# A change to a kernel

A Trainium2 kernel in raw Bass. Each change is traced through the code before it is run; then its result is given, and at the end why.

## The inputs

From the reference program:

~~~python
D_MODEL = 1024
BATCH = 1
SEQ = 1024
DEPTH = 1
DEC_BATCH = 8
DEC_SEQ = 4
PAST_LEN = 1024
PAGE_SIZE = 128
A_HEADS = 8
A_HEAD_DIM = 64
A_ROT_DIM = A_HEAD_DIM // 4
A_PATTERNS = ((128, 1), (512, 4), (2048, 16))
A_MAX_WINDOW = 2048
A_WIDTH = A_HEADS * A_HEAD_DIM
B_HEADS = 8
B_NOPE_DIM = 64
B_ROPE_DIM = 32
B_V_DIM = 64
B_Q_LORA = 384
B_KV_LORA = 256
D_FF = 4 * D_MODEL
PLE_DIM = 256
ROPE_THETA = 500000.0
RMS_EPS = 1e-6
Q_BLOCK = 128
IN_SPLITS = (A_WIDTH, A_WIDTH, A_WIDTH, B_Q_LORA, B_KV_LORA, B_ROPE_DIM, D_MODEL, D_MODEL)
D_IN = sum(IN_SPLITS)
kernel_name = 'hybrid_dilated_mla_decoder_step'
_drawn_inputs = setup_inputs
def setup_inputs(seed: int = 0) -> dict:
    key = jax.random.key(seed)
    ks = jax.random.split(key, 26)
    n_pages = PAST_LEN // PAGE_SIZE
    n_used = DEC_BATCH * n_pages
    n_phys = (5 * n_used + 3) // 4
    wb = min(A_MAX_WINDOW, PAST_LEN)
    f32 = jnp.float32
    def nrm(k, shape, scale=1.0):
        return jax.random.normal(k, shape, f32) * scale
    def gain(k, shape):
        return 1.0 + 0.05 * jax.random.normal(k, shape, f32)
    page_table = jax.random.permutation(ks[6], n_phys)[:n_used].reshape(DEC_BATCH, n_pages).astype(jnp.int32)
    return {
        'x_prompt': nrm(ks[0], (BATCH, SEQ, D_MODEL)),
        'x_sample': nrm(ks[1], (DEC_BATCH, DEC_SEQ, D_MODEL)),
        'cache_win_k': nrm(ks[2], (DEPTH, DEC_BATCH, wb, A_HEADS, A_HEAD_DIM)),
        'cache_win_v': nrm(ks[3], (DEPTH, DEC_BATCH, wb, A_HEADS, A_HEAD_DIM)),
        'cache_ckv': nrm(ks[4], (DEPTH, n_phys, PAGE_SIZE, B_KV_LORA)),
        'cache_kpe': nrm(ks[5], (DEPTH, n_phys, PAGE_SIZE, B_ROPE_DIM)),
        'page_table': page_table,
        'p_prompt': nrm(ks[7], (DEPTH, BATCH, SEQ, PLE_DIM)),
        'p_sample': nrm(ks[8], (DEPTH, DEC_BATCH, DEC_SEQ, PLE_DIM)),
        'g_mix': gain(ks[9], (DEPTH, D_MODEL)),
        'w_in': nrm(ks[10], (DEPTH, D_MODEL, D_IN), D_MODEL ** -0.5),
        'g_q': gain(ks[11], (DEPTH, B_Q_LORA)),
        'w_uq': nrm(ks[12], (DEPTH, B_Q_LORA, B_HEADS * (B_NOPE_DIM + B_ROPE_DIM)), B_Q_LORA ** -0.5),
        'g_kv': gain(ks[13], (DEPTH, B_KV_LORA)),
        'w_uk': nrm(ks[14], (DEPTH, B_KV_LORA, B_HEADS, B_NOPE_DIM), B_KV_LORA ** -0.5),
        'w_uv': nrm(ks[15], (DEPTH, B_KV_LORA, B_HEADS, B_V_DIM), B_KV_LORA ** -0.5),
        'w_oa': nrm(ks[16], (DEPTH, A_WIDTH, D_MODEL), A_WIDTH ** -0.5),
        'w_ob': nrm(ks[17], (DEPTH, B_HEADS * B_V_DIM, D_MODEL), (B_HEADS * B_V_DIM) ** -0.5),
        'w_o': nrm(ks[18], (DEPTH, D_MODEL, D_MODEL), D_MODEL ** -0.5),
        'g_ffn': gain(ks[19], (DEPTH, D_MODEL)),
        'w_up': nrm(ks[20], (DEPTH, D_MODEL, D_FF), D_MODEL ** -0.5),
        'w_down': nrm(ks[21], (DEPTH, D_FF, D_MODEL), D_FF ** -0.5),
        'g_ple': gain(ks[22], (DEPTH, D_MODEL)),
        'w_ple_gate': nrm(ks[23], (DEPTH, D_MODEL, D_MODEL), D_MODEL ** -0.5),
        'w_ple': nrm(ks[24], (DEPTH, PLE_DIM, D_MODEL), PLE_DIM ** -0.5),
        'g_final': gain(ks[25], (D_MODEL,)),
    }
def setup_inputs(seed=0):
    import zlib
    import numpy as np
    out = dict(_drawn_inputs(seed))
    spreads = {}
    factors = {'cache_kpe': 3.624, 'g_q': 8.0, 'g_ple': 22.136}
    for name, (base, spread) in spreads.items():
        noise = np.random.default_rng([zlib.crc32(name.encode()), seed]).standard_normal(out[name].shape)
        drawn = base * np.exp(spread * noise) if base else spread * noise
        out[name] = __import__('jax').numpy.asarray(drawn.astype(out[name].dtype))
    for name, factor in factors.items():
        out[name] = (out[name] * factor).astype(out[name].dtype)
    return out
~~~

## The kernel

This version passes the check below. Parts that the changes do not touch are left out, as marked.

~~~python
import itertools
from contextlib import ExitStack
import numpy as np
import concourse.bass as bass
from concourse import mybir
F32 = mybir.dt.float32
F32R = mybir.dt.float32r
I32 = mybir.dt.int32
ALU = mybir.AluOpType
ACT = mybir.ActivationFunctionType
P = 128
D = 1024
# ... lines 13 to 20 left out
KD = D // P
# ... lines 22 to 190 left out
    half = g.nhalf[:out.shape[0], :].to_broadcast(list(out.shape))
    pool.tensor_tensor(out, out, half, ALU.pow).then_inc(done, 1)
def project_natural(g):
# ... lines 194 to 248 left out
    def low_part(eng, b, ks):
        n = BLK_COLS[b][1]
        return eng.tensor_tensor(w_lo[:, b % 2, ks, :n], w_st[:, ks, :n], w_hi[:, b % 2, ks, :n].bitcast(F32), ALU.subtract)
    halves = (slice(0, KD // 2), slice(KD // 2, KD))
    parts_to = lambda b: b + 2
    with nc.Block() as block:
# ... lines 255 to 326 left out
        def _(pool):
            for n in range(2 * NT):
# ... lines 329 to 331 left out
                pool.tensor_tensor(g.h_lo[where], hg[:, n % 2, :, :ROWS[t]], g.h_hi[where].bitcast(F32),
                                   ALU.subtract).then_inc(lo_done, 1)
# ... lines 334 to 552 left out
def rotate(dve, x, half, cos, sin, ra, rb, heads, step, at, done, turn):
# ... lines 554 to 563 left out
    dve.tensor_tensor(x1, ra[:, 0], rb[:, 0], ALU.subtract).then_inc(step, 1)
# ... lines 565 to 585 left out
def in_pairs(eng, n, body, peel=True):
# ... lines 587 to 634 left out
    before = lambda n, odd: len(range(odd, n, 2))
# ... lines 636 to 894 left out
def project_latents(g):
# ... lines 896 to 916 left out
    with nc.Block() as block:
# ... lines 918 to 924 left out
        def _(pool):
            pool.memset(q_nat[:, :, :].rearrange("p b (a e) -> p b a e", e=QW)[:, :, :, BH:P], 0.0).then_inc(clear, 1)
            for t in range(NT):
# ... lines 928 to 931 left out
                pool.tensor_tensor(cq_lo[:, t % 2, :, :r], cq_x[:, t % 2, :, :r], cq_hi[:, t % 2, :, :r].bitcast(F32),
                                   ALU.subtract).then_inc(cq_lo_s, 1)
                if t < NT - 1:
                    toks = slice(t * P, t * P + r)
                    pool.wait_ge(ck_hi_s, t + 1)
                    pool.tensor_tensor(ckv_lo[:, :, toks], g.ckv_t[:, :, toks], ckv_hi[:, :, toks].bitcast(F32),
                                       ALU.subtract).then_inc(ck_lo_s, 1)
# ... lines 939 to 944 left out
                if t < NT - 1:
# ... lines 946 to 949 left out
                    pool.tensor_tensor(lo[part], w[part], hi[part].bitcast(F32), ALU.subtract).then_inc(w_lo_s, 1)
# ... lines 951 to 1114 left out
        def _(dve):
            def low_query_weights(k):
                dve.wait_ge(uq_hi_s, k + 1)
                dve.tensor_tensor(uq_lo[:, k, :], g.w_uq_sb[:, k, :], uq_hi[:, k, :].bitcast(F32), ALU.subtract).then_inc(uq_lo_s, 1)
# ... lines 1119 to 1137 left out
            def rotate_queries(t):
# ... lines 1139 to 1150 left out
                dve.tensor_tensor(x1, ra[:r, 0], rb[:r, 0], ALU.subtract).then_inc(l_step, 1)
# ... lines 1152 to 1185 left out
def attend_latent(g, ahead):
# ... lines 1187 to 1215 left out
    with nc.Block() as block:
# ... lines 1217 to 1269 left out
        def _(dve):
# ... lines 1271 to 1289 left out
            def take(s):
# ... lines 1291 to 1296 left out
                dve.tensor_tensor(g.o_lo[place], src, g.o_hi[place].bitcast(F32), ALU.subtract).then_inc(o_got, 1)
# ... lines 1298 to 1361 left out
def attend_window(g, window):
# ... lines 1363 to 1374 left out
    late_hi_s = sem("late_hi")
# ... lines 1376 to 1382 left out
    with nc.Block() as block:
# ... lines 1384 to 1470 left out
        def _(dve):
# ... lines 1472 to 1486 left out
            def take(n):
# ... lines 1488 to 1493 left out
                dve.tensor_tensor(place(g.o_lo), src, place(g.o_hi).bitcast(F32), ALU.subtract).then_inc(o_got, 1)
# ... lines 1495 to 1497 left out
            for s in range(N):
                if s == N // 2:
                    late = (slice(None), slice(0, H // 2), slice(SEQ, T))
                    dve.tensor_copy(g.o_hi[late], g.o_late[:, :, :]).then_inc(late_hi_s, 1)
                    dve.wait_ge(late_hi_s, 1)
                    dve.tensor_tensor(g.o_lo[late], g.o_late[:, :, :], g.o_hi[late].bitcast(F32), ALU.subtract)
# ... lines 1504 to 1531 left out
    x, half = divmod(m, 2)
# ... lines 1533 to 1585 left out
def attend_latent_sample(g, ahead, window):
# ... lines 1587 to 1626 left out
        x, half = divmod(job, 2)
# ... lines 1628 to 1636 left out
        half = (odd - probs_at[b]) % 2
# ... lines 1638 to 1642 left out
    with nc.Block() as block:
# ... lines 1644 to 1813 left out
        def _(dve):
# ... lines 1815 to 1820 left out
                                         accum_out=top[:, b, 0:1]).then_inc(s_got, 1)
            def invert(b):
                dve.wait_ge(e_done, b + 1)
                dve.reciprocal(top[:, b, 3:4], top[:, b, 2:3]).then_inc(inv_done, 1)
            def take_new(b):
                dve.wait_ge(pt_full, b + 1)
                dve.tensor_copy(prob_t[:TDEC, NPAGE, :], g.bank[:TDEC, 2, P:2 * P]).then_inc(new_got, 1)
            def take_values(b):
                dve.wait_ge(o_full, b + 1)
                dve.wait_ge(inv_done, b + 1)
                if b >= 1:
                    dve.wait_ge(ot_full, b)
                dve.tensor_scalar(o_nat[:, :], g.bank[:, 7, :KL], top[:, b, 3:4], None, ALU.mult).then_inc(o_taken, 1)
            def take_result(b):
                dve.wait_ge(ot_full, b + 1)
                dve.tensor_copy(o_t[:, :, BATCH * b:BATCH * (b + 1), :].rearrange("p k s c -> p k (s c)"),
                                g.bank[:, 7, KL:].rearrange("p (k c) -> p k c", k=2)).then_inc(ot_got, 1)
            for s in batch(0):
                take_keys(dve.tensor_copy, dve, s, 1)
            dve.wait_ge(mask_in, 16 * BATCH)
            largest(0)
            take_keys(dve.tensor_copy, dve, 4, 1)
            take_keys(dve.tensor_copy, dve, 5, 1)
            invert(0)
            take_probs(dve.tensor_copy, dve, 0, 1)
            take_new(0)
            take_keys(dve.tensor_copy, dve, 6, 1)
            take_values(0)
            take_keys(dve.tensor_copy, dve, 7, 1)
            take_result(0)
            largest(1)
            for m in (1, 3):
                take_window(dve.tensor_copy, dve, m)
            invert(1)
            take_probs(dve.tensor_copy, dve, 1, 1)
            take_new(1)
            take_window(dve.tensor_copy, dve, 5)
            take_values(1)
            take_window(dve.tensor_copy, dve, 7)
            take_result(1)
            take_window(dve.tensor_copy, dve, 9)
            dve.wait_ge(uv_full, 1)
            for odd in range(2):
                lo = E * odd
                src = g.bank[lo:lo + E, odd, :P].rearrange("p (a c) -> p a c", a=4)
                place = (slice(lo, lo + E), slice(H // 2, H), slice(SEQ, T))
                dve.tensor_copy(g.o_hi[place], src).then_inc(o_hi_s, 1)
                dve.wait_ge(o_hi_s, odd + 1)
                dve.tensor_tensor(g.o_lo[place], src, g.o_hi[place].bitcast(F32), ALU.subtract)
            for m in (11, 13, 15):
                take_window(dve.tensor_copy, dve, m)
HALF = T // 2
CW = HALF // 2
NP = FF // (2 * P)
Q = 4 * P
PRODUCTS = ("p1", "p2", "p6", "p5", "p7", "p3", "p4")
DOWN = ("d0", "d1", "d2", "d3")
# ... lines 1878 to 1883 stand in the diff
Y_ACT, Y_DVE = (0, 2, 3, 5, 7), (1, 4, 6, 8)
C_NAMES = ("c11", "c12", "c21", "c22")
QUADS = {True: ("c22", "c21", "c12", "c11"), False: ("c11", "c22", "c21", "c12")}
COPIES = {True: ("c11", "c12", "c22", "c21"), False: ("c11", "c21", "c22")}
TAKES = {True: ("c22+x", "c21+p3", "c22+p5", "c22f", "c21+p5", "c21f", "c12+x", "c12f", "c11+p2", "c11f"),
         False: ("c11+p2", "c11f", "c22+x", "c22f", "c21+z", "c21f", "c12f")}
SUMS = {True: ("t3", "t1", "t2", "t4"), False: ("t1", "t2", "t3", "t4")}
def program_of_products():
    order = [(0, name) for name in ("p1", "p7", "p6", "p3", "p5", "p4", "p2")]
    for i in range(1, LAST):
        order += [(i, name) for name in PRODUCTS[:2] + DOWN + PRODUCTS[2:]]
    order += [(LAST, name) for name in PRODUCTS[:2] + ("d0",) + PRODUCTS[2:]]
    return order + [(LAST, "d1"), (NP, "d0"), (LAST, "d2"), (NP, "d1"), (LAST, "d3"), (NP, "d2"), (NP, "d3")]
ORDER = program_of_products()
ENTRY = {key: n for n, key in enumerate(ORDER)}
ENDS = list(itertools.accumulate(6 if name in DOWN else 1 for _, name in ORDER))
DONE = dict(zip(ORDER, ENDS))
ENDS_OF_CHUNKS = 6 * sum(name in DOWN for _, name in ORDER)
CHUNK = dict(zip(ORDER, itertools.accumulate([0] + [6 if name in DOWN else 0 for _, name in ORDER[:-1]])))
def bank_of(i, name):
    if i == 0:
        return {"p1": 0, "p6": 0, "p4": 0, "p7": 2, "p3": 2, "p5": 4, "p2": 6}[name]
    x = 2 * (i % 2)
    return {"p1": x, "p6": x, "p7": x, "p4": x, "p2": 2 - x, "p5": 4, "p3": 4}[name]
def loads_of(n):
    if n >= 4:
        quad = "w21" if n == 4 else "w22"
        return [(i, quad) for i in range(NP)] + [(NP, "d2" if n == 4 else "d3")]
    j = n % 2
    own, downs = ("w11", "w12")[j], ("d0", "d2") if j == 0 else ("d1", "d3")
    keys = []
    for i in range(NP + 1):
        if i == NP:
            keys += [(NP, ("d0", "d1")[j])] if n >= 2 else []
        elif i % 2 == n // 2:
            keys.append((i, own))
        elif i:
            keys += [(i, name) for name in downs]
    return keys
QUAD = {key: (n, at) for n in range(6) for at, key in enumerate(loads_of(n))}
def takes_until(i, label):
    return sum(len(TAKES[j == 0]) for j in range(i)) + TAKES[i == 0].index(label) + 1
def copies_until(i, name):
    return sum(len(COPIES[j == 0]) for j in range(i)) + COPIES[i == 0].index(name) + 1
def quads_until(i, name):
    return 4 * i + QUADS[i == 0].index(name) + 1
def sums_until(i, name):
    return 4 * i + SUMS[i == 0].index(name) + 1
class Step:
    def __init__(self, g, kind, w, act, out=None, gain=None, per_unit=3):
        self.kind, self.w, self.act, self.out, self.gain, self.per_unit = kind, w, act, out, gain, per_unit
        self.prev = g.steps[-1] if g.steps else None
        self.unit, self.chunk, self.turn, self.part, self.square = g.units, g.chunks, g.turns, g.parts, 2 * NCH * KD
        g.steps.append(self)
        g.units += KD
        g.chunks += per_unit * KD
        g.turns += KD // 2 * (2 if kind == "merge" else 1)
        g.parts += NCH * KD if out else 0
def run_tail(g):
# ... lines 1943 to 1951 left out
    g.k_hi, g.k_lo, g.k_sum = [], [], []
# ... lines 1953 to 1978 left out
    g.wp_hi = room("w_ple_hi", [P, 2, D], F32R)
    g.wp = Room(nc, room.next)("w_ple_sb", [P, 2, D])
    g.wp_lo = room("w_ple_lo", [P, 2, D], F32R)
# ... lines 1982 to 1990 left out
    (g.hg_s, g.hi_s, g.lo_s, g.sq_s, g.acc_s, g.clear_s, g.x_in, g.sum_s, g.stat_s, g.mean_s, g.root_s,
     g.diag_s, g.bc_s, g.bc_got, g.p_in, g.wp_in, g.p_hi_s, g.p_lo_s, g.wp_lo_s, g.sig_s, g.px_s, g.pdone_s, g.y_full) = map(g.sem, (
         "t_hg", "t_hi", "t_lo", "t_sq", "t_acc", "t_clear", "t_x_in", "t_sum", "t_stat", "t_mean", "t_root",
         "t_diag", "t_bc", "t_bc_got", "t_p_in", "t_wp_in", "t_p_hi", "t_p_lo", "t_wp_lo", "t_sig", "t_px", "t_pdone", "t_y_full"))
    (g.k_sum_s, g.k_hi_s, g.k_lo_pool, g.k_lo_dve, g.late_hi_s, g.late_lo_dve, g.late_lo_pool) = map(g.sem, (
# ... lines 1996 to 2010 left out
    with nc.Block() as block:
        @block.sync
        def _(sp):
# ... lines 2014 to 2028 left out
            sp.wait_ge(g.m_done, DONE[LAST, "p4"])
            sp.dma_start(g.wp[:, :, :], g.w_ple[0].rearrange("(k p) c -> p k c", p=P)).then_inc(g.wp_in, 16)
# ... lines 2031 to 2137 left out
            def merge_pair(i, last=False):
                for q in range(6):
                    act.wait_ge(g.hg_s, i * 6 + merge.part + q + 1)
                    act.activation(chunk_of(z[0], i, q), g.hg[:, q % 2:q % 2 + 1, :], ACT.Copy).then_inc(g.hi_s, 1)
                    if last and q == 2:
                        high_of_weights(act, g, 0)
                    if not (last and q >= 4):
                        load_gates(act, g, i + (q + 2) // 6, (q + 2) % 6, i * 6 + q + 1)
            merge_pair(0)
            with act.Fori(1, KD // 2 - 1) as i:
                merge_pair(i)
            merge_pair(KD // 2 - 1, last=True)
            high_of_weights(act, g, 1)
            for m in range(KD):
                high_of_unit(act, g, m)
            round_mlp(act, g)
            def ple_pair(i, order=IN_TURN):
                def sigmoid(q):
                    act.wait_ge(g.free, i * 12 + ple.chunk + 2 * q + 1)
                    act.activation(g.sig[:, q % 2, :], g.ple_tmp[:, q % 2, :], ACT.Sigmoid).then_inc(g.sig_s, 1)
                def square(q):
                    act.wait_ge(g.px_s, i * 6 + q + 1)
                    act.wait_ge(g.acc_s, i * 6 + 2 * NCH * KD + q)
                    act.activation(g.sq[:, :].unsqueeze(1), chunk_at(g.x, i, order[q]), ACT.Square).then_inc(g.sq_s, 1)
                if first(i):
                    for q in range(3):
                        sigmoid(q)
                    for q in range(3):
                        square(q)
                for q in range(3 if first(i) else 0, 6):
                    sigmoid(q)
                    if order is BY_CHUNK and q == 5:
                        take_y(g, act, 0)
                    square(q)
            ple_pair(0)
            with act.Fori(1, KD // 2 - 1) as i:
                ple_pair(i)
            ple_pair(KD // 2 - 1, BY_CHUNK)
            for t in Y_ACT[1:]:
                take_y(g, act, t)
def take_output_unit(dve, g, m):
    st = g.out_step
    for c in range(NCH):
        n = NCH * m + c
        x = g.x[:, m:m + 1, c * CH:(c + 1) * CH]
        bank = (NCH * (m % 2) + c) % 6
        dve.wait_ge(g.full, st.chunk + n + 1)
        dve.tensor_tensor(x, g.bank[:, bank:bank + 1, :CH], x, ALU.add).then_inc(g.free, 1)
        if m < KD - 1 or c < NCH - 1:
            add_square(dve, g, g.rstd_bc, c, n + 1)
        if m == KD - 1 and c == 1:
            sum_weights(dve, g, 0, "t3")
            sum_weights(dve, g, 0, "t1")
    dve.wait_ge(g.free, st.chunk + NCH * (m + 1))
    k = m % 4
    near, far = g.x[:, k, :HALF], g.x[:, k, HALF:]
# ... lines 2194 to 2211 stand in the diff
        act.wait_ge(g.full, g.out_step.chunk + NCH * KD)
    act.wait_ge(g.k_sum_s, 3 * k + 5)
    act.activation(g.k_hi[4][:, k, :], g.c[C_NAMES[k]][:, :], ACT.Copy).then_inc(g.late_hi_s, 1)
def late_part(g, n, half):
    ks, cols = slice(2 * half, 2 * half + 2), {5: slice(0, HALF), 6: slice(HALF, T)}[n]
    return g.x[:, 4 + 2 * half:6 + 2 * half, cols], g.k_hi[n][:, ks, :], g.k_lo[n][:, ks, :]
def high_late(act, g, n, half):
    src, hi, _ = late_part(g, n, half)
# ... lines 2220 to 2226 stand in the diff
    act.wait_ge(g.w_loaded[j], (m // 2 + st.turn + 1) * 16)
    act.wait_ge(g.full, st.chunk - 6 if m == 0 else st.chunk + NCH * (m - 1))
    act.activation(g.out_w[0][:, j], g.w_stage[:, j], ACT.Copy).then_inc(g.out_hi, 1)
def low_of_weights(pool, g, j, m):
    pool.wait_ge(g.full, g.out_step.chunk - 6 if m == 0 else g.out_step.chunk + NCH * (m - 1))
    pool.wait_ge(g.out_hi, m + 1)
    pool.tensor_tensor(g.out_w[1][:, j], g.w_stage[:, j], g.out_w[0][:, j].bitcast(F32), ALU.subtract).then_inc(g.w_split, 1)
def square_of_chunk(act, g, m, c):
    n = NCH * m + c
    act.wait_ge(g.free, g.out_step.chunk + n + 1)
    if n:
        act.wait_ge(g.acc_s, n)
    act.activation(g.sq[:, :].unsqueeze(1), g.x[:, m:m + 1, c * CH:(c + 1) * CH], ACT.Square).then_inc(g.sq_s, 1)
def high_of_unit(act, g, m):
    for c in range(NCH):
        if m == KD - 1 and c == 0:
            gain_first(act, g, 0, "w11")
            high_entry(act, g, 0, "p1")
            gain_first(act, g, 0, "w12")
        if m == KD - 1 and c == 1:
            gain_first(act, g, 0, "w21")
            gain_first(act, g, 0, "w22")
        if m == KD - 1 and c == 2:
            high_entry(act, g, 0, "p7")
        square_of_chunk(act, g, m, c)
    if m + 2 < KD:
        high_of_weights(act, g, m + 2)
    k = m % 4
    if m < 4:
        act.activation(g.k_hi[0][:, k, :], g.x[:, m, :HALF], ACT.Copy).then_inc(g.k_hi_s, 1)
        act.wait_ge(g.k_sum_s, m + 1)
        act.activation(g.k_hi[1][:, k, :], g.k_sum[1][:, k, :], ACT.Copy).then_inc(g.k_hi_s, 1)
    elif m < KD - 1:
        for n in (2, 3):
            high_of_sum(act, g, m, n)
def high_of_sum(act, g, m, n):
    act.wait_ge(g.k_sum_s, 3 * m - 8 + n)
    act.activation(g.k_hi[n][:, m % 4, :], g.k_sum[n][:, m % 4, :], ACT.Copy).then_inc(g.k_hi_s, 1)
def low_of_unit(pool, g, m):
    k = m % 4
    for n in range(2):
        pool.wait_ge(g.k_hi_s, 2 * m + n + 1)
        which = ((0, 1) if m < 4 else (2, 3))[n]
        if which == 2:
            pool.wait_ge(g.k_sum_s, 3 * m - 5)
        src = g.x[:, m, :HALF] if which == 0 else g.k_sum[which][:, k, :]
        pool.tensor_tensor(g.k_lo[which][:, k, :], src, g.k_hi[which][:, k, :].bitcast(F32), ALU.subtract).then_inc(g.k_lo_pool, 1)
def low_of_last(dve, g, n):
    dve.wait_ge(g.k_hi_s, 2 * KD - 3 + n)
    dve.tensor_tensor(g.k_lo[n][:, 3, :], g.k_sum[n][:, 3, :], g.k_hi[n][:, 3, :].bitcast(F32), ALU.subtract).then_inc(g.k_lo_dve, 1)
def wait_slot(eng, g, i, name):
    n = ENTRY[i, name]
    if n >= 3:
        eng.wait_ge(g.m_done, ENDS[n - 3])
    else:
        eng.wait_ge(g.full, g.out_step.chunk + NCH * (KD if n else KD - 1))
# ... lines 2283 to 2294 left out
def load_mlp(sp, g):
# ... lines 2296 to 2304 left out
    for i in range(NP):
        if i == 0:
# ... lines 2307 to 2312 left out
            after(i, "p5")
            load_quad(sp, g, 1, "w21")
            after(i, "p4")
# ... lines 2316 to 2330 left out
        if 0 < i < LAST:
            after(i, "p5")
# ... lines 2333 to 2337 left out
            after(i, "p4")
            load_down(sp, g, i + 1, "d1")
    after(LAST, "p5")
# ... lines 2341 to 2345 left out
    after(LAST, "p4")
# ... lines 2347 to 2354 left out
def wait_gained(eng, g, i, name):
    if (i, name) in FIRST_GAINS:
        eng.wait_ge(g.gained_first, FIRST_GAINS.index((i, name)) + 1)
    else:
        eng.wait_ge(g.gained, GAINS.index((i, name)) + 1)
# ... lines 2360 to 2372 left out
    pool.tensor_tensor(raw, raw, g.gains[:, 1, k:k + 4].unsqueeze(2).to_broadcast([P, 4, P]), ALU.mult).then_inc(g.gained, 1)
def quad_of(g, i, name):
    return g.raw[QUAD[i, name][0]][:, :]
def sum_weights(dve, g, i, name):
    product = g.e_sum[slot_of(i, "p6")][:, :]
    if name == "t1":
        wait_gained(dve, g, i, "w11")
        wait_gained(dve, g, i, "w21")
        if i == 0:
            dve.wait_ge(g.summed, sums_until(0, "t3"))
        out, one, other = quad_of(g, i, "w21"), quad_of(g, i, "w21"), quad_of(g, i, "w11")
    elif name == "t2":
        wait_gained(dve, g, i, "w22")
        dve.wait_ge(g.summed, sums_until(i, "t1"))
        wait_slot(dve, g, i, "p6")
        out, one, other = product, quad_of(g, i, "w22"), quad_of(g, i, "w21")
    elif name == "t3" and i == 0:
        wait_gained(dve, g, i, "w21")
        wait_gained(dve, g, i, "w22")
        dve.wait_ge(g.w_split, g.out_step.unit + KD)
        out, one, other = g.raw[2][:, :], quad_of(g, i, "w22"), quad_of(g, i, "w21")
    elif name == "t3":
        dve.wait_ge(g.summed, sums_until(i, "t2"))
        dve.wait_ge(g.e_ready, ENTRY[i, "p1"] + 1)
        out, one, other = quad_of(g, i, "w11"), product, quad_of(g, i, "w11")
    else:
        wait_gained(dve, g, i, "w12")
        dve.wait_ge(g.summed, sums_until(i, "t2"))
        if i:
            dve.wait_ge(g.e_ready, ENTRY[i, "p2"] + 1)
        out, one, other = g.raw[3][:, :] if i == 0 else quad_of(g, i, "w12"), quad_of(g, i, "w12"), product
    dve.tensor_tensor(out, one, other, ALU.subtract).then_inc(g.summed, 1)
def source_of(g, i, name):
    if name in DOWN:
        return quad_of(g, i, name)
    if name == "p6":
        return g.e_sum[slot_of(i, name)][:, :]
    if i == 0 and name in ("p7", "p4"):
        return g.raw[{"p7": 2, "p4": 3}[name]][:, :]
    return quad_of(g, i, {"p1": "w11", "p2": "w12", "p5": "w21", "p7": "w11", "p3": "w22", "p4": "w12"}[name])
def high_entry(act, g, i, name):
    if name in DOWN:
        wait_raw(act, g, i, name)
    elif name in ("p1", "p2", "p3"):
        wait_gained(act, g, i, {"p1": "w11", "p2": "w12", "p3": "w22"}[name])
    else:
        act.wait_ge(g.summed, sums_until(i, {"p5": "t1", "p6": "t2", "p7": "t3", "p4": "t4"}[name]))
    if name != "p6":
        wait_slot(act, g, i, name)
    act.activation(g.e_hi[slot_of(i, name)][:, :], source_of(g, i, name), ACT.Copy).then_inc(g.e_hi_s, 1)
def low_entry(pool, g, i, name):
    s = slot_of(i, name)
    pool.wait_ge(g.e_hi_s, ENTRY[i, name] + 1)
    if name == "p6":
        pool.wait_ge(g.summed, sums_until(i, "t4"))
    pool.tensor_tensor(g.e_lo[s][:, :], source_of(g, i, name), g.e_hi[s][:, :].bitcast(F32), ALU.subtract).then_inc(g.e_ready, 1)
# ... lines 2429 to 2439 stand in the diff
            scale_quad(pool, g, i, "w21")
        low_entry(pool, g, i, "p2")
        if i == LAST:
            scale_quad(pool, g, i, "w22")
        low_entry(pool, g, i, "d0")
        if i < LAST:
            scale_quad(pool, g, i, "w21")
            scale_quad(pool, g, i, "w22")
        if i < LAST:
            for name in DOWN[1:]:
                low_entry(pool, g, i, name)
            scale_quad(pool, g, i + 1, "w11")
        low_entry(pool, g, i, "p6")
        if i < LAST:
            scale_quad(pool, g, i + 1, "w12")
        for name in PRODUCTS[3:]:
            low_entry(pool, g, i, name)
def split_last(pool, g, stage, split, at):
    low_entry(pool, g, LAST, "d1")
    pool.wait_ge(g.taken, takes_until(LAST, "c12f"))
# ... lines 2460 to 2465 stand in the diff
            low_entry(pool, g, LAST, "d3")
            low_entry(pool, g, NP, "d2")
        if m == 4:
            low_entry(pool, g, NP, "d3")
            low_of_gate(pool, g, 0)
        low_of_unit_input(pool, g, m, g.h3_lo_s)
def split_ple(pool, g, stage, split, j, n):
    one = g.ones[:, 0:1].unsqueeze(2).to_broadcast([P, KD, P])
    pool.tensor_tensor(stage[:, j], stage[:, j], g.gains[:, 2, :].unsqueeze(2).to_broadcast([P, KD, P]), ALU.mult).then_inc(g.ple_gained, 1)
    pool.wait_ge(g.ple_gained, n - g.steps[-1].unit)
    pool.tensor_tensor(split[:, j, 0], stage[:, j], one, ALU.mult).then_inc(g.w_hi, 1)
    pool.wait_ge(g.w_hi, n - KD)
    pool.tensor_tensor(split[:, j, 1], stage[:, j], split[:, j, 0].bitcast(F32), ALU.subtract).then_inc(g.w_split, 1)
def multiply_product(pe, g, i, name):
    s, n, bank = slot_of(i, name), TOKENS[name], bank_of(i, name)
    onto = name in ("p6", "p4") or (i > 0 and name in ("p7", "p3"))
    w, v = (x[s][:, :].rearrange("p (k c) -> p k c", k=4) for x in (g.e_hi, g.e_lo))
    pe.wait_ge(g.e_ready, ENTRY[i, name] + 1)
    for c in range(2):
        out, cols = g.bank[:, bank + c, :CW], slice(c * CW, (c + 1) * CW)
        for k in range(4):
            a, b = g.k_hi[n][:, k, cols], g.k_lo[n][:, k, cols]
            pe.matmul(out, w[:, k], a, start=k == 0 and not onto, stop=False, skip_group_check=onto)
            pe.matmul(out, w[:, k], b, start=False, stop=False, skip_group_check=onto)
            last = pe.matmul(out, v[:, k], a, start=False, stop=k == 3, skip_group_check=onto)
    last.then_inc(g.m_done, 1)
def multiply_down(pe, g, i, name):
    s, first_chunk = slot_of(i, name), CHUNK[i, name]
    w, v = (x[s][:, :].rearrange("p (k c) -> p k c", k=2) for x in (g.e_hi, g.e_lo))
    a_hi, a_lo = g.a[1 if i == NP else 0]
    pe.wait_ge(g.e_ready, ENTRY[i, name] + 1)
    if name == "d0":
        pe.wait_ge(g.a_lo_s, 4 * i)
    for q in range(6):
        n = first_chunk + q
        unit, c = slice(q // 3 * P, (q // 3 + 1) * P), q % 3
        if q == -first_chunk % 4 and (name == "d0" and i <= LAST or (i, name) == (LAST, "d1")):
            done = LAST if name == "d1" else i - 1
            pe.wait_ge(g.taken, takes_until(done, "c21+z" if done else "c11+p2"))
        if n >= 4:
            pe.wait_ge(g.x_added, n - 3)
        out, cols = g.bank[:, 4 + n % 4, :CH], slice(c * CH, (c + 1) * CH)
        for k in range(2):
            pe.matmul(out, w[:, k, unit], a_hi[:, k, cols], start=k == 0, stop=False)
            pe.matmul(out, w[:, k, unit], a_lo[:, k, cols], start=False, stop=False)
            last = pe.matmul(out, v[:, k, unit], a_hi[:, k, cols], start=False, stop=k == 1)
        last.then_inc(g.m_done, 1)
def multiply_mlp(pe, g):
    st = g.out_step
    for i, name in ORDER:
        if name in DOWN:
            multiply_down(pe, g, i, name)
            continue
        if i == 0:
            if name == "p1":
                pe.wait_ge(g.free, st.chunk + NCH * KD - 4)
# ... lines 2522 to 2524 left out
            elif name == "p6":
# ... lines 2526 to 2534 left out
            elif name == "p5":
                pe.wait_ge(g.stat_s, 2)
                pe.wait_ge(g.late_lo_dve, 4)
            elif name == "p4":
# ... lines 2539 to 2541 left out
            elif name == "p2":
                pe.wait_ge(g.bc_got, 2)
                pe.wait_ge(g.late_lo_pool, 2)
        elif name == "p1":
            if i == 1:
                pe.wait_ge(g.bc_got, 3)
            pe.wait_ge(g.taken, takes_until(i - 1, "c21+p3" if i == 1 else "c11+p2"))
        elif name == "p2":
            pe.wait_ge(g.taken, takes_until(i - 1, "c12+x" if i == 1 else "c12f"))
        elif name == "p6":
            pe.wait_ge(g.copied_c, copies_until(i, "c11"))
        elif name == "p5":
            chunks = 24 * i if i < LAST else 24 * (LAST - 1) + 6
            pe.wait_ge(g.x_added, max(n + 1 for n in range(chunks - 4, chunks) if n % 4 < 2))
        elif name == "p7":
            pe.wait_ge(g.copied_c, copies_until(i, "c21"))
        elif name == "p3":
            pe.wait_ge(g.copied_c, copies_until(i, "c22"))
        elif name == "p4":
            pe.wait_ge(g.taken, takes_until(i, "c22+x"))
        multiply_product(pe, g, i, name)
def halves_of(g, bank):
    return g.bank[:, bank:bank + 2, :CW]
def halved(x):
    return x.rearrange("p (b c) -> p b c", b=2)
def take(dve, g, i, label):
    at, name = takes_until(i, label), label[:3]
    c = g.c[name][:, :]
    t = int(name[2]) - 1
    rstd = g.rstd_bc[:, t * HALF:(t + 1) * HALF]
    if label[3] == "f":
        if i > 0 and name == "c12":
            dve.wait_ge(g.m_done, DONE[i, "p4"])
            dve.wait_ge(g.a_lo_s, quads_until(i - 1, name))
            dve.scalar_tensor_tensor(halved(c), halves_of(g, bank_of(i, "p4")), 0.0, halved(rstd), ALU.max, ALU.mult).then_inc(g.taken, 1)
            return
        dve.wait_ge(g.taken, at - 1)
        if i == 0:
            dve.wait_ge(g.bc_got, 3)
        dve.scalar_tensor_tensor(c, c, 0.0, rstd, ALU.max, ALU.mult).then_inc(g.taken, 1)
        return
    product = {"x": {"c12": "p4", "c22": "p6" if i == 0 else "p7"}.get(name), "z": "p3"}.get(label[4:], label[4:])
    dve.wait_ge(g.m_done, DONE[i, product])
    dve.wait_ge(g.copied_c, copies_until(i, "c21" if (i, label) == (0, "c22+x") else name))
    dve.wait_ge(g.taken, at - 1)
    dve.tensor_tensor(halved(c), halved(c), halves_of(g, bank_of(i, product)), ALU.add).then_inc(g.taken, 1)
def place_of(g, i, name, part):
    mh, th = int(name[1]) - 1, int(name[2]) - 1
    return g.a[1 if i == LAST else 0][part][:, mh, th * HALF:(th + 1) * HALF]
def low_quad(dve, g, i, name):
    dve.wait_ge(g.a_hi_s, quads_until(i, name))
    dve.tensor_tensor(place_of(g, i, name, 1), g.c[name][:, :], place_of(g, i, name, 0).bitcast(F32), ALU.subtract).then_inc(g.a_lo_s, 1)
def add_down(dve, g, i, name, qs=range(6)):
    for q in qs:
        n = CHUNK[i, name] + q
        m, c = 2 * int(name[1]) + q // 3, q % 3
        x = g.x[:, m, c * CH:(c + 1) * CH]
# ... lines 2599 to 2614 stand in the diff
    take_factors(dve, g, 0, 3, CW)
    for label in ("c22f", "c21+p5", "c21f"):
        take(dve, g, 0, label)
    low_quad(dve, g, 0, "c22")
    for label in ("c12+x", "c12f"):
        take(dve, g, 0, label)
    low_quad(dve, g, 0, "c21")
    for label in ("c11+p2", "c11f"):
        take(dve, g, 0, label)
    low_quad(dve, g, 0, "c12")
    low_quad(dve, g, 0, "c11")
    for i in range(1, NP):
        if i == LAST:
            for name in ("t1", "t2", "t3", "t4"):
                sum_weights(dve, g, i, name)
        take(dve, g, i, "c11+p2")
        take(dve, g, i, "c11f")
        if i < LAST:
            add_down(dve, g, i, "d0")
            sum_weights(dve, g, i, "t1")
            add_down(dve, g, i, "d1")
            add_down(dve, g, i, "d2", (0,))
            for name in ("t2", "t3", "t4"):
                sum_weights(dve, g, i, name)
            add_down(dve, g, i, "d2", range(1, 6))
            add_down(dve, g, i, "d3")
            low_quad(dve, g, i, "c11")
        else:
            add_down(dve, g, i, "d0")
        take(dve, g, i, "c22+x")
        take(dve, g, i, "c22f")
        if i == LAST:
            low_quad(dve, g, i, "c11")
        low_quad(dve, g, i, "c22")
        take(dve, g, i, "c21+z")
        take(dve, g, i, "c21f")
        take(dve, g, i, "c12f")
        low_quad(dve, g, i, "c21")
        if i == LAST:
            add_down(dve, g, LAST, "d1", (0, 1))
        low_quad(dve, g, i, "c12")
    dve.memset(g.stat[:, :], float(D)).then_inc(g.stat_s, 1)
    add_down(dve, g, LAST, "d1", range(2, 6))
    dve.wait_ge(g.clear_s, 2)
# ... lines 2659 to 2666 stand in the diff
        if m == 4:
            add_down(dve, g, LAST, "d3")
        add_down(dve, g, NP, name, range(m % 2 * 3, m % 2 * 3 + 3))
        if m:
            add_last_squares(dve, g, m - 1)
    low_of_unit_input(dve, g, KD - 1, g.h3_lo_last)
    add_last_squares(dve, g, KD - 1)
def add_last_squares(dve, g, m):
    dve.wait_ge(g.sq_s, NCH * (KD + m + 1))
    if m:
        dve.wait_ge(g.acc_s, NCH * (KD + m))
    dve.tensor_tensor(g.rstd_bc[:, :], g.rstd_bc[:, :], g.squares_of[:, :], ALU.add).then_inc(g.acc_s, NCH)
def low_of_unit_input(eng, g, m, done):
    eng.wait_ge(g.h3_hi_s, m + 1)
    eng.tensor_tensor(g.h3[1][:, m, :], g.x[:, m, :], g.h3[0][:, m, :].bitcast(F32), ALU.subtract).then_inc(done, 1)
def copy_c(act, g, i, name):
    product = {"c11": "p1", "c12": "p7", "c21": "p6", "c22": "p5" if i else "p7"}[name]
    act.wait_ge(g.m_done, DONE[i, product])
    if i:
        act.wait_ge(g.a_lo_s, quads_until(i - 1, name))
    else:
        act.wait_ge(g.late_lo_dve, LATE.index(C_NAMES.index(name)) + 1)
    act.activation(halved(g.c[name][:, :]), halves_of(g, bank_of(i, product)), ACT.Copy).then_inc(g.copied_c, 1)
def square_quad(act, g, i, name):
    act.wait_ge(g.taken, takes_until(i, name + "f"))
    act.activation(g.c[name][:, :], g.c[name][:, :], ACT.Square).then_inc(g.a_sq, 1)
def high_quad(act, g, i, name):
    act.wait_ge(g.a_sq, quads_until(i, name))
    if i:
        act.wait_ge(g.m_done, DONE[(i, "p5") if i == LAST else (i, "d3")])
# ... lines 2697 to 2718 stand in the diff
    gain_first(act, g, 1, "w12")
    high_entry(act, g, 1, "p1")
    for name in ("c22", "c21"):
        square_quad(act, g, 0, name)
        high_quad(act, g, 0, name)
    high_entry(act, g, 1, "p2")
    square_quad(act, g, 0, "c12")
    high_quad(act, g, 0, "c12")
    high_entry(act, g, 1, "d0")
    square_quad(act, g, 0, "c11")
    high_quad(act, g, 0, "c11")
    for i in range(1, NP):
        copy_c(act, g, i, "c11")
        if i < LAST:
            high_entry(act, g, i, "d1")
            high_entry(act, g, i, "d2")
        else:
            high_entry(act, g, i, "p6")
            high_entry(act, g, i, "p5")
        square_quad(act, g, i, "c11")
        if i < LAST:
            for name in ("d3", "p6", "p5"):
                high_entry(act, g, i, name)
        high_entry(act, g, i, "p7")
        if i < LAST:
            high_quad(act, g, i, "c11")
        copy_c(act, g, i, "c21")
        high_entry(act, g, i, "p3")
        copy_c(act, g, i, "c22")
        high_entry(act, g, i, "p4")
        if i == LAST:
            high_quad(act, g, i, "c11")
        high_entry(act, g, *((i + 1, "p1") if i < LAST else (LAST, "d1")))
        square_quad(act, g, i, "c22")
        high_quad(act, g, i, "c22")
        high_entry(act, g, *((i + 1, "p2") if i < LAST else (NP, "d0")))
        square_quad(act, g, i, "c21")
        high_quad(act, g, i, "c21")
        high_entry(act, g, *((i + 1, "d0") if i < LAST else (LAST, "d2")))
        square_quad(act, g, i, "c12")
        high_quad(act, g, i, "c12")
    act.wait_ge(g.wp_in, 16)
    act.activation(g.wp_hi[:, :, :], g.wp[:, :, :], ACT.Copy).then_inc(g.p_hi_s, 1)
    act.wait_ge(g.p_in, 16)
    act.activation(g.p_hi[:, :, :], g.p_t[:, :, :], ACT.Copy).then_inc(g.p_hi_s, 1)
    high_entry(act, g, NP, "d1")
    for m in range(KD):
        if m == 2:
            high_entry(act, g, LAST, "d3")
            high_entry(act, g, NP, "d2")
        if m == 4:
            high_entry(act, g, NP, "d3")
            act.wait_ge(g.e_ready, ENTRY[LAST, "d3"] + 1)
            high_of_gate(act, g, 0)
        act.wait_ge(g.x_added, CHUNK[NP, f"d{m // 2}"] + m % 2 * 3 + 3)
        act.activation(g.h3[0][:, m, :], g.x[:, m, :], ACT.Copy).then_inc(g.h3_hi_s, 1)
# ... lines 2775 to 2787 left out
def low_of_gate(pool, g, m):
    pool.wait_ge(g.w_hi, g.steps[-1].unit + m + 1 - KD)
    pool.tensor_tensor(g.ple_w[:, m, 1], g.ple_stage[:, m], g.ple_w[:, m, 0].bitcast(F32), ALU.subtract).then_inc(g.w_split, 1)
def wait_y(eng, g, t):
    taken = Y_DVE if t in Y_DVE else Y_ACT
    eng.wait_ge(g.y_got[t in Y_DVE], taken.index(t) + 1)
# ... lines 2794 to 2801 left out
        eng.activation(out, src, ACT.Copy, scale=g.root[:r, t:t + 1]).then_inc(g.y_got[0], 1)
def load_merge_unit(sp, g, m, j):
    for half, w in enumerate((g.w_oa, g.w_ob)):
# ... lines 2805 to 2813 left out
def split_weights(pool, g, j, n):
# ... lines 2815 to 2817 left out
    pool.tensor_tensor(g.wu_lo[:, j], g.w_stage[:, j], g.wu_hi[:, j].bitcast(F32), ALU.subtract).then_inc(g.w_split, 1)
def low_parts(pool, g, st, i, j):
    if not st.out:
        return
    for c in range(NCH):
        q = 3 * j + c
        pool.wait_ge(g.hi_s, i * 6 + st.part + q + 1)
        pool.tensor_tensor(chunk_of(st.out[1], i, q), g.hg[:, q % 2:q % 2 + 1, :], chunk_of(st.out[0], i, q).bitcast(F32),
                           ALU.subtract).then_inc(g.lo_s, 1)
# ... lines 2827 to 2835 left out
        for half in range(2):
# ... lines 2837 to 2879 left out
def embed_unit(pe, g, st, m):
# ... lines 2881 to 2896 left out
    def embedding(c):
# ... lines 2898 to 2902 left out
        for k in range(2):
            w, v = g.wp_hi[:, k, m * P:(m + 1) * P], g.wp_lo[:, k, m * P:(m + 1) * P]
# ... lines 2905 to 2909 left out
    if m == 0:
        pe.wait_ge(g.wp_lo_s, 1)
# ... lines 2912 to 2929 left out
def embed_last_pair(pe, g, st):
# ... lines 2931 to 2945 left out
    def embedding(p):
# ... lines 2947 to 2950 left out
        for k in range(2):
            w, v = g.wp_hi[:, k, m * P:(m + 1) * P], g.wp_lo[:, k, m * P:(m + 1) * P]
# ... lines 2953 to 2981 left out
def copy_feature_sums(dve, g):
    dve.wait_ge(g.sum_s, 1)
    dve.wait_ge(g.stat_s, 1)
    dve.tensor_copy(g.stat[:, :NT - 1], g.bank[:, 5, :NT - 1])
    dve.tensor_copy(g.stat[:NS, NT - 1:], g.bank[:NS, 5, NT - 1:NT]).then_inc(g.stat_s, 1)
# ... lines 2987 to 3035 left out
        half = rot // 2
# ... lines 3037 to 3064 left out
~~~

## The check

Each version is built for the chip and then run in the instruction-level simulator with its race detector on. The run must end, and the outputs must be finite and agree with the reference within bounds. A version can fail by a data race, a semaphore race, a deadlock, NaN or inf, wrong values, a read of memory that it has not written, or a refusal by the build. The simulator fills memory that was never written with NaN and refuses most reads of bytes that still belong to an earlier tile. The race detector takes semaphore waits and drains, with what follows from them, as order. Queue order serves between TensorE's matmuls and transposes, except in the row-tile case below; on another engine it does not order a compute instruction's write after an earlier compute instruction's read, whatever the distance. It also counts as data races, when nothing orders them, two engines on one PSUM bank and 32-partition quadrant, reads included; two matmuls from different row tiles of one tiling mode into one bank and quadrant; and two Pool instructions in which different Q7 cores both read or both write the same 16 partitions, the cores being counted from each operand's start partition. A wait on an engine's compute instruction covers its earlier compute instructions. Most reads of SBUF or PSUM bytes last written under another tensor's name are refused, padding included.

## Change 1, to the kernel above

~~~diff
--- before.py
+++ after.py
@@ -1878,6 +1878,7 @@
 TOKENS = {"p1": 0, "p7": 1, "p6": 2, "p3": 3, "p5": 4, "p2": 5, "p4": 6}
 LAST = NP - 1
 LATE = (0, 1, 3, 2)
+LATE_HIGHS = (0, 1, 3, (5, 0), 2, (6, 0), (6, 1), (5, 1))
 IN_TURN = tuple((q // 3, q % 3) for q in range(6))
 BY_CHUNK = ((0, 0), (0, 1), (1, 0), (1, 1), (0, 2), (1, 2))
 EARLY = 5
@@ -2194,18 +2195,20 @@
     if m < 4:
         dve.tensor_tensor(g.k_sum[1][:, k, :], near, far, ALU.subtract).then_inc(g.k_sum_s, 1)
         return
+    if m == KD - 1:
+        sum_weights(dve, g, 0, "t2")
+        sum_weights(dve, g, 0, "t4")
     both = g.c[C_NAMES[k]]
     dve.tensor_tensor(both[:, :], far, g.x[:, m, HALF:], ALU.add).then_inc(g.k_sum_s, 1)
     dve.wait_ge(g.k_sum_s, 3 * m - 7)
     dve.tensor_tensor(g.k_sum[2][:, k, :], both[:, :], near, ALU.subtract).then_inc(g.k_sum_s, 1)
     if m == KD - 1:
-        sum_weights(dve, g, 0, "t2")
-        sum_weights(dve, g, 0, "t4")
         low_of_both(dve, g, 0)
+        low_of_last(dve, g, 2)
     dve.wait_ge(g.k_sum_s, 3 * m - 6)
     dve.tensor_tensor(g.k_sum[3][:, k, :], g.x[:, m, :HALF], g.k_sum[2][:, k, :], ALU.subtract).then_inc(g.k_sum_s, 1)
 def low_of_both(dve, g, k):
-    dve.wait_ge(g.late_hi_s, LATE.index(k) + 1)
+    dve.wait_ge(g.late_hi_s, LATE_HIGHS.index(k) + 1)
     dve.tensor_tensor(g.k_lo[4][:, k, :], g.c[C_NAMES[k]][:, :], g.k_hi[4][:, k, :].bitcast(F32), ALU.subtract).then_inc(g.late_lo_dve, 1)
 def high_of_both(act, g, k):
     if k == 0:
@@ -2220,7 +2223,7 @@
     act.activation(hi, src, ACT.Copy).then_inc(g.late_hi_s, 1)
 def low_late(eng, g, n, half, done):
     src, hi, lo = late_part(g, n, half)
-    eng.wait_ge(g.late_hi_s, {6: 5, 5: 7}[n] + half)
+    eng.wait_ge(g.late_hi_s, LATE_HIGHS.index((n, half)) + 1)
     eng.tensor_tensor(lo, src, hi.bitcast(F32), ALU.subtract).then_inc(done, 1)
 def high_of_weights(act, g, m):
     st, j = g.out_step, m % 2
@@ -2429,11 +2432,12 @@
 def split_mlp(pool, g):
     for n in range(7):
         low_entry(pool, g, *ORDER[n])
-        if ORDER[n][1] == "p4":
+        if ORDER[n][1] == "p5":
+            low_late(pool, g, 5, 0, g.late_lo_pool)
             pool.wait_ge(g.stat_s, 2)
             inverse_root(pool, g, g.stat[:, :], g.stat[:, :], 1.0 / D, g.mean_s, 1, g.root_s)
-            for half in range(2):
-                low_late(pool, g, 5, half, g.late_lo_pool)
+        if ORDER[n][1] == "p4":
+            low_late(pool, g, 5, 1, g.late_lo_pool)
     for i in range(1, NP):
         low_entry(pool, g, i, "p1")
         if i == LAST:
@@ -2460,6 +2464,8 @@
     pool.memset(g.rstd_bc[:, :], 0.0).then_inc(g.clear_s, 1)
     low_entry(pool, g, NP, "d0")
     low_entry(pool, g, LAST, "d2")
+    pool.wait_ge(g.p_hi_s, 1)
+    pool.tensor_tensor(g.wp_lo[:, :, :], g.wp[:, :, :], g.wp_hi[:, :, :].bitcast(F32), ALU.subtract).then_inc(g.wp_lo_s, 1)
     low_entry(pool, g, NP, "d1")
     for m in range(KD - 1):
         if m == 2:
@@ -2599,16 +2605,15 @@
         dve.wait_ge(g.m_done, DONE[i, name] - 5 + q)
         dve.tensor_tensor(x, g.bank[:, 4 + n % 4, :CH], x, ALU.add).then_inc(g.x_added, 1)
 def accumulate_mlp(dve, g):
-    low_of_last(dve, g, 2)
     add_square(dve, g, g.rstd_bc, NCH - 1, NCH * KD)
     low_of_both(dve, g, 1)
     low_of_last(dve, g, 3)
     low_of_both(dve, g, 3)
     low_of_both(dve, g, 2)
+    copy_feature_sums(dve, g)
     low_late(dve, g, 6, 0, g.late_lo_dve)
     low_late(dve, g, 6, 1, g.late_lo_dve)
     take(dve, g, 0, "c22+x")
-    copy_feature_sums(dve, g)
     make_factors(dve, g, 0)
     take(dve, g, 0, "c21+p3")
     take(dve, g, 0, "c22+p5")
@@ -2659,8 +2664,6 @@
     for m in range(KD):
         name = f"d{m // 2}"
         if m == 2:
-            dve.wait_ge(g.p_hi_s, 1)
-            dve.tensor_tensor(g.wp_lo[:, :, :], g.wp[:, :, :], g.wp_hi[:, :, :].bitcast(F32), ALU.subtract).then_inc(g.wp_lo_s, 1)
             add_down(dve, g, LAST, "d2")
             dve.wait_ge(g.p_hi_s, 2)
             dve.tensor_tensor(g.p_lo[:, :, :], g.p_t[:, :, :], g.p_hi[:, :, :].bitcast(F32), ALU.subtract).then_inc(g.p_lo_s, 1)
@@ -2697,22 +2700,22 @@
     act.activation(place_of(g, i, name, 0), g.c[name][:, :], ACT.Copy).then_inc(g.a_hi_s, 1)
 def round_mlp(act, g):
     high_of_both(act, g, 0)
+    high_entry(act, g, 0, "p6")
     high_of_sum(act, g, KD - 1, 2)
-    high_entry(act, g, 0, "p6")
     copy_c(act, g, 0, "c11")
     high_of_both(act, g, 1)
     high_of_sum(act, g, KD - 1, 3)
     high_entry(act, g, 0, "p3")
     high_of_both(act, g, 3)
+    high_entry(act, g, 0, "p5")
     copy_c(act, g, 0, "c12")
+    high_late(act, g, 5, 0)
     copy_c(act, g, 0, "c22")
     high_of_both(act, g, 2)
-    high_entry(act, g, 0, "p5")
     high_late(act, g, 6, 0)
     high_late(act, g, 6, 1)
     copy_c(act, g, 0, "c21")
     high_entry(act, g, 0, "p4")
-    high_late(act, g, 5, 0)
     high_late(act, g, 5, 1)
     high_entry(act, g, 0, "p2")
     gain_first(act, g, 1, "w11")
~~~

### Trace

1. The diff, in order.
 - `LATE_HIGHS` is a new table of eight places for `late_hi_s`.
 - `take_output_unit`: for m = 7, sums t2 and t4 move ahead of `both`; `low_of_last(2)` comes in before `k_sum[3]`.
 - `low_of_both` and `low_late` take their waits from the table.
 - `split_mlp`: (5,0) and `inverse_root` move from p4 to p5; (5,1) stays at p4.
 - `split_last`: the `wp_lo` subtraction comes to Pool, and leaves DVE in a later hunk.
 - `accumulate_mlp`: `low_of_last(2)` leaves; `copy_feature_sums` goes before the two (6, half) lows.
 - `round_mlp`: p6 moves before the sum, p5 before the c12 copy, (5,0) before the c22 copy.

2. Does every `late_hi_s` wait match ACT's new order? `round_mlp` issues both(0), both(1), both(3), late(5,0), both(2), late(6,0), late(6,1), late(5,1). Counts 1 to 8 fall on 0, 1, 3, (5,0), 2, (6,0), (6,1), (5,1), which is `LATE_HIGHS` item by item. Waits become 1, 2, 3 and 5 for both 0, 1, 3, 2; 6 and 7 for token 6; 4 and 8 for token 5. One engine makes all the increments, so each wait has one meaning. `late_lo_dve` still goes 0, 1, 3, 2 and then the two sixes, as `LATE` and the PE wait of 4 at p5 expect.

3. Do the counts hold in `take_output_unit` at m = 7? Units 0 to 3 give `k_sum_s` 4, units 4 to 6 bring it to 13. `both` makes 14, `k_sum[2]` 15, `k_sum[3]` 16. The waits are 3*7-7 = 14 and 3*7-6 = 15. ACT's `high_of_sum(7, 2)` waits 21-8+2 = 15. `k_hi_s` stands at 8+6 = 14 after unit 6, so sum 2 makes 15, and `low_of_last(2)` waits 16-3+2 = 15. That read of `k_sum[2]` is ordered through ACT's own wait, which a Vector read-after-write needs, since the Trainium skill's VectorE page says queue order alone leaves it stale.

4. Can the new wait on ACT inside the unit lock? DVE now stands at `k_hi_s` 15. ACT must pass both(0) (full and an old sum), then p6, which waits `summed` 3. t2 is number 3 in `SUMS[True]`, now issued before `both`. It waits the w22 gain, t1, and, in `wait_slot` with n = 2, full for all units. ACT gives the gains in `high_of_unit(7)` at c = 0 and 1, before its c = 2 square, whose `acc_s` 23 DVE gives in the unit loop. No part needs `k_sum[3]` or the last `add_square`. ACT then reaches sum 2 and DVE goes on.

5. Do t2 and t4 clobber anything by coming first? They write `e_sum` for p6 and `raw[3]`; `both` writes `g.c["c22"]` from x, and x and c22 are read long afterwards in both versions. t2's full wait precedes its write, and p6's `e_hi` write on ACT follows `summed` 3, so it inherits that full wait. Pool's p6 entry still asks `summed` 4. This closes on those waits.

6. ACT's entries must increment `e_hi_s` in `ORDER`: p1, p7, p6, p3, p5, p4, p2. New ACT order: p1 and p7 in `high_of_unit`, then p6, p3, p5, p4, p2. It agrees. p5 has n = 4, so it waits `ENDS[1]`, p7 done, as the c12 copy right after it does anyway. p7 needs nothing that ACT does later in the printed lines.

7. Does the earlier `copy_feature_sums` lock? It waits `sum_s` 1. The PE lines that raise it are left out, but p5 waits `stat_s` 2 before overwriting banks 4 and 5, so the sums must precede p5 on PE. What p6 and p3 need from DVE on the printed lines includes the two `low_of_last` parts and lows that let ACT copy c11, c12, c22 (`late_lo_dve` 1, 2, 3); all stand before `copy_feature_sums`. `add_square` 24 does too. Bank 5 is then read before p5 may write it, held by `stat_s` 2. The moved function keeps its own waits on `sum_s` and `stat_s`.

8. Pool: after p5 it waits `late_hi_s` 4, then `stat_s` 2. e_ready for p3 and p5 is already given, and DVE gets to `stat_s` 2 through both(2) (`late_hi_s` 5), which ACT reaches after the c22 copy without Pool. `inverse_root` then precedes p4's entry. PE's p4 and the factors follow later, so no ring appears. Then (5,1) waits 8, which ACT makes after its p4 entry. `late_lo_pool` reaches 2 for p2.

9. Is `high_late(5, 0)` safe that early? `high_late` has no wait. It reads `g.x[:, 4:6, :HALF]`, final since ACT waited `g.free` to 24 in `square_of_chunk`. The add_downs that rewrite x come after `take(1, "c11+p2")`, hence after p2 of i = 0, which waited `late_lo_pool` 2. It writes `k_hi[5][:, 0:2]`. Before the change p6 was known done here, through the c21 copy; now only p1 and p7 are, and `late_lo_dve` only 2. If those bytes are shared with token 2 or `k_sum[3]`, nothing orders the write; with tokens 0 or 1 it is covered, as token 6 was. The allocation lines are left out, so the doubt cannot become a finding.

10. The `wp_lo` move. Pool waits `p_hi_s` 1, the increment of ACT's `wp_hi`, which itself follows `wp_in` 16. Both operands are thus written, in SBUF, fp32 subtract as in other Pool lines, so legal. The slot: (LAST,d2) has `wait_slot` on the entry three before, (LAST,p4), so all products are finished. `wp` itself is loaded on that same condition. PE's `wp_lo_s` 1 has one source. ACT reaches `wp_hi` without (NP,d1) on Pool: the square and high of c12 need only DVE's takes. DVE keeps `p_hi_s` 2 for `p_lo`. The removed block's wait of 1 is implied by that 2.

11. The forecast: every count matches, and the new waits form no ring. The riskiest new access is ACT's write of `k_hi[5][:, 0:2]`, closed on the printed lines by the c12 copy's wait on p7; its possible overlap stays the one open risk. The change is expected to hold.

Verdict before the run: it passes the check (chance of passing: 75 in 100).

### Result

The version failed with a data race.

~~~text
RaceCondition: Single-core race (core 0)
READ(k_sum2_12576) without proper synchronization with prior op WRITE(k_lo2_12577) which is DVE instruction #1313, but this READ is only synchronized with DVE instructions through #1311.
Prior Instruction I-21396 : DVE TensorTensor wait:S[k_hi]>=15 out=[dt.float32r@k_lo2_12577_set+1584:[[2112, 128], [1, 528]]] in=[dt.float32@k_sum2_12576_set+1584:[[2112, 128], [1, 528]], dt.float32@k_hi2_12575_set+1584:[[2112, 128], [1, 528]]] op=AluOpType.subtract  update:S[k_lo_dve]++1
Current Instruction I-21398 : DVE TensorTensor wait:S[k_sum]>=15 out=[dt.float32@k_sum3_12579_set+1584:[[2112, 128], [1, 528]]] in=[dt.float32@x_res_12630_set+7392:[[8448, 128], [1, 528]], dt.float32@k_sum2_12576_set+1584:[[2112, 128], [1, 528]]] op=AluOpType.subtract  update:S[k_sum]++1
~~~

## Trying a fix

At m = 7 the subtraction into `k_sum[3][:, 3]` (I-21398, `k_sum_s` >= 15) reads `k_sum[2][:, 3]` after `low_of_last(dve, g, 2)` (I-21396, `k_hi_s` >= 15, DVE #1313) wrote `k_lo[2][:, 3]`. The message reports these as a conflict at the same offset, 1584, so `k_lo2` lies on `k_sum2`: the low part replaces the sum that is still needed. The added call before `k_sum[3]` set this off. A wait in that place would only deliver the low part as the sum. `low_of_unit` shows the rule: for `which == 2` it waits `k_sum_s` 3m-5, the count of `k_sum[3]`. The repair therefore puts the call after `k_sum[3]` and gives it the wait 3*7-5 = 16, because neither Vector queue order nor `k_hi_s` 15 orders the overwrite after that read. No later sum reads `k_sum[3]`, so `low_of_last(3)` is clear.

~~~diff
--- before.py
+++ after.py
@@ -2205,7 +2205,9 @@
     if m == KD - 1:
         low_of_both(dve, g, 0)
-        low_of_last(dve, g, 2)
     dve.wait_ge(g.k_sum_s, 3 * m - 6)
     dve.tensor_tensor(g.k_sum[3][:, k, :], g.x[:, m, :HALF], g.k_sum[2][:, k, :], ALU.subtract).then_inc(g.k_sum_s, 1)
+    if m == KD - 1:
+        dve.wait_ge(g.k_sum_s, 3 * m - 5)
+        low_of_last(dve, g, 2)
 def low_of_both(dve, g, k):
     dve.wait_ge(g.late_hi_s, LATE_HIGHS.index(k) + 1)
~~~

`k_sum[3]` now reads the true sum, and the wait for 16 orders that read before `k_lo[2]` is written. DVE itself has already issued the increment to 16, and ACT needs only 15 for `k_hi_s` 15, so no ring forms. `k_lo_dve` keeps its order, token 2 before token 3. What remains is a fault hidden behind the first, above all the earlier write of `k_hi[5]`, whose allocation is left out, or the move of `wp_lo`. Chance of passing: 80 in 100.

The patched version passed the check.

The pass confirms that the low part has to follow `k_sum[3]`; the patched version was not run on a chip. The patch cures the fault and gives up only the early place of `low_of_last(2)`. The run does not prove the wait for 16 necessary: the kernel before the change passed with the call at the head of `accumulate_mlp`, and printed no such wait there. The early `k_hi[5]` write passed too.

## Why change 1 failed

The deciding rule, from the message: a low part written over its own source has to come after the last reader of that source. Before the change the call came later in program order, at the head of `accumulate_mlp`; the printed lines show nothing that made the overwrite wait for that read there, and queue order does not do so for the race detector.

A chip would be harmed: `k_sum[3]` would subtract the low part, apart from a possibly stale tail, since the Trainium skill's VectorE page reports stale reads behind an unwaited write on that engine.

The trace in hindsight. Step 3's counts hold, but it stopped short. It ordered `low_of_last(2)`'s read of `k_sum[2]` ("That read of `k_sum[2]` is ordered through ACT's own wait") and never asked what its output overwrites. That left unchecked whether `k_lo[2]` has bytes of its own. Step 1 had noted that the call "comes in before `k_sum[3]`", yet no step compared the two neighbours. Step 11 was false in its turn: it called the `k_hi[5]` overlap "the one open risk", while this other overlap had not been asked about.

`low_of_unit` hints at the sharing. At m = 4 its wait for token 2 is 7, the increment of `k_sum[3]`: the count is 4 before the unit, and `both`, `k_sum[2]` and `k_sum[3]` follow. The subtraction behind that wait reads no `k_sum[3]`, so for its operands alone the wait would be needless.

Step 9's doubt, the early `k_hi[5]` write, was left as it stood, and the patched version passed with it.

To carry over. When a low-part subtraction is moved ahead of another reader of its source, check whether output and source share bytes. A sibling routine's wait on a semaphore count that its own operands do not need, as in `low_of_unit`, is a sign that they may.
